# A change to a kernel

A Trainium2 kernel in raw Bass. Each change is traced through the code before it is run; then its result is given, and at the end why.

## The inputs

From the reference program:

~~~python
D_MODEL = 1024
BATCH = 1
SEQ = 512
DEPTH = 2
N_MIXERS = 2
RMS_EPS = 1e-6
ROPE_THETA = 10000.0
Q_BLOCK = 128
MAX_POS_OFFSET = 4096
DA_HEADS = 8
DA_QK_DIM = 64
DA_V_DIM = 2 * DA_QK_DIM
DA_WIDTH = DA_HEADS * DA_V_DIM
MLA_HEADS = 8
MLA_Q_LORA = 384
MLA_KV_LORA = 256
MLA_NOPE = 128
MLA_ROPE = 64
MLA_V = 128
MLA_WIDTH = MLA_HEADS * MLA_V
MLA_IN = MLA_Q_LORA + MLA_KV_LORA + MLA_ROPE + MLA_WIDTH
DEPTH_2 = 1
D_MIX = D_MODEL
HEAD_DIM = 64
D_ATTN = D_MIX // 2
N_HEADS = D_ATTN // HEAD_DIM
D_CONV = D_MIX - D_ATTN
D_IN = 3 * D_ATTN + 2 * D_CONV
CONV_WIDTH = 31
DILATED_BRANCHES = ((128, 1), (512, 4), (2048, 16))
ATTN_BLOCK = 128
N_GROUPS = 4
EXPERTS_PER_GROUP = 8
N_EXPERTS = N_GROUPS * EXPERTS_PER_GROUP
TOP_K_INNER = 2
D_EXPERT = D_MODEL // 2
MOE_BLOCK = 256
NORM_EPS = 1e-6
N_MOD = 6
_drawn_inputs = setup_inputs
def setup_inputs(seed=0):
    out = dict(first_inputs(seed))
    for name, value in second_inputs(seed + 1).items():
        if name != "x":
            out[name + "_2"] = value
    return out
def setup_inputs(seed=0):
    import zlib
    import numpy as np
    out = dict(_drawn_inputs(seed))
    spreads = {}
    factors = {'norm_g0': 4.371,
     'lam_q1': 4.156,
     'lam_k1': 5.876,
     'lam_q2': 8.0,
     'lam_k2': 8.0,
     'subln_g': 5.071,
     'ada_b1': 3.972,
     'norm_g1': 7.307,
     'q_a_norm_g': 8.0,
     'kv_a_norm_g': 6.588,
     'b_mod_2': 4.143,
     'g_norm1_2': 8.0,
     'conv_b_2': 8.0,
     'conv_ln_g_2': 8.0,
     'conv_ln_b_2': 8.0,
     'g_norm2_2': 4.768,
     'b_router_group_2': 5.712,
     'b_router_expert_2': 8.0}
    for name, (base, spread) in spreads.items():
        noise = np.random.default_rng([zlib.crc32(name.encode()), seed]).standard_normal(out[name].shape)
        drawn = base * np.exp(spread * noise) if base else spread * noise
        out[name] = __import__('jax').numpy.asarray(drawn.astype(out[name].dtype))
    for name, factor in factors.items():
        out[name] = (out[name] * factor).astype(out[name].dtype)
    return out
~~~

## The kernel

This version passes the check below. Parts that the changes do not touch are left out, as marked.

~~~python
import math
from contextlib import ExitStack
import numpy as np
import concourse.bass as bass
from concourse import mybir
F32 = mybir.dt.float32
I32 = mybir.dt.int32
ALU = mybir.AluOpType
ACT = mybir.ActivationFunctionType
AX = mybir.AxisListType
P = 128
T = 512
TT = T // P
D = 1024
KT = D // P
W = 512
# ... lines 17 to 21 left out
Q_LORA, KV_LORA, NOPE, ROPE, MLA_V = 384, 256, 128, 64, 128
MLA_SCALE = (NOPE + ROPE) ** -0.5
ALIBI_DIM = 64
# ... lines 25 to 28 left out
EXPERTS = GROUPS * PER_GROUP
FF = 512
FT = FF // P
WIDE, NARROW = 64, 32
FIXED, BIG, MIDDLE = 3, 7, 7
SMALL = EXPERTS - FIXED - BIG - MIDDLE
ROWS_OF = [WIDE] * FIXED + [2 * WIDE] * BIG + [WIDE] * MIDDLE + [NARROW] * SMALL
FIRST_ROW = [sum(ROWS_OF[:r]) for r in range(EXPERTS)]
# ... lines 37 to 39 left out
PAIRS_OUT_AT = 3
GATED = ((0, slice(0, T // 2)), (1, slice(0, T // 2)), (0, slice(T // 2, T)), (1, slice(T // 2, T)), (2, slice(0, T)), (3, slice(0, T)))
OVER = 16
# ... lines 43 to 48 stand in the diff
SLOT = 4
WIDE_ROWS = sum(ROWS_OF[:EXPERTS - SMALL])
N_WIDE = WIDE_ROWS // WIDE
# ... lines 52 to 60 left out
K_IDENT, K_UPPER, K_ONES, K_INV = 0, 128, 256, 384
K_IOTA4, K_IOTA32, K_SLOTS = 385, 389, 421
# ... lines 63 to 66 left out
K_COLS = K_TOKEN + TT
# ... lines 68 to 92 left out
class Steps:
    def __init__(self, eng, sem):
        self.eng, self.sem, self.n = eng, sem, 0
# ... lines 96 to 99 left out
    def settle(self, n=None):
        n = self.n if n is None else n
        if n > 0:
            self.eng.wait_ge(self.sem, n)
# ... lines 104 to 120 left out
def fused_kernel(nc, a, out, xs, ys, table):
    with ExitStack() as ctx:
        def sb(name, shape, dt=F32):
            return ctx.enter_context(nc.sbuf_tensor(name, shape, dt))
        def sem(name):
            return ctx.enter_context(nc.semaphore(name))
# ... lines 127 to 139 left out
        k_sb = sb("k_sb", [P, K_COLS])
# ... lines 141 to 143 left out
        norm_row = sb("norm_row", [P, D])
        mix = sb("mix", [P, 3, W])
        probsT = sb("probsT", [P, 2, W])
# ... lines 147 to 155 left out
        aff = [sb(f"aff{i}", [P, 8]) for i in range(4)]
# ... lines 157 to 167 left out
        score_banks = ctx.enter_context(nc.psum_tensor("score_banks", [P, 4, W], F32))
        psum = [score_banks[:, i, :] for i in range(4)]
        psum += [ctx.enter_context(nc.psum_tensor(f"bank{i}", [P, W], F32)) for i in range(4, 8)]
        ident = k_sb[:, K_IDENT:K_IDENT + P]
# ... lines 172 to 178 left out
        C_tok, D_tok = tok(bufC), tok(bufD)
# ... lines 180 to 186 left out
        NE = EXPERTS
        logits, by_e = route_buf(TT, GROUPS + NE), [route_buf(TT, NE) for _ in range(4)]
        masked, hit, cand, mask_v = by_e
# ... lines 190 to 194 left out
        best_at, place = route_buf(2 * TT), route_buf(2 * TT)
        SHARED = 4 * NE + 1
        shared, table_rows = route_buf(SHARED), route_buf(SHARED)
        item_cmp = route_buf(OVER, NE)
        over_f = route_buf(OVER + 2)
# ... lines 200 to 206 stand in the diff
            buf, lo = (bufD, 2048) if n < 10 else (bufB, 3072) if n < 20 else (bufD, 0)
            return buf[:, lo + n % 2 * W:lo + (n % 2 + 1) * W]
        def summed(n):
            return n if n > 0 else 1
        def c_loads():
            return [(silu_c[:, 8 * n:8 * n + 8], a[name][0].rearrange("(p k) -> p k", p=P)) for n, name in enumerate(("c", "c_2"))]
        def first_loads():
            return [(k_sb[:, :], a["constants"]), (bufE[:, 0:T].bitcast(I32), a["positions"].to_broadcast([P, T]))]
        def table_loads():
            loads = []
            rows = lambda name: (a[name][0] if len(a[name].shape) == 2 else a[name]).rearrange("(r c) -> r c", c=P)
# ... lines 218 to 246 left out
        act_filled, act_freed = sem("act_bank_filled"), sem("act_bank_freed")
        tr_filled, tr_freed = sem("transposed_bank_filled"), sem("transposed_bank_freed")
        dve_filled, dve_freed = sem("dve_bank_filled"), sem("dve_bank_freed")
        act_step, dve_step, pool_step = sem("act_step"), sem("dve_step"), sem("pool_step")
# ... lines 251 to 254 left out
        xn_ready, x_ready = sem("xn_ready"), sem("x_ready")
# ... lines 256 to 273 left out
        rows_zeroed = sem("row_buffers_zeroed")
# ... lines 275 to 281 left out
        onehot_ready, order_ready = sem("onehot_ready"), sem("expert_order_ready")
        xs_out, slots_out = sem("normed_rows_stored"), sem("slots_scattered")
        first_slots_in, slots_in = sem("first_slots_loaded"), sem("slots_loaded")
        over_slots_in = [sem(f"further_slots_loaded{m}") for m in range(2)]
        select_ready, summed_up, sum_taken = sem("selection_ready"), sem("results_summed"), sem("results_taken")
# ... lines 287 to 293 stand in the diff
        by_bank = lambda name: [sem(f"{name}_{j}") for j in "ab"]
        gu_done, down_done = by_bank("gate_up_done"), by_bank("down_done")
        hT_done, hT_copied = by_bank("h_transposed"), by_bank("h_transposed_copied")
        sg_ready, h_ready, y_ready = by_bank("silu_gate_ready"), by_bank("h_ready"), by_bank("y_ready")
        out_done = sem("out_stored")
        xg_scaled = sem("rows_scaled")
# ... lines 300 to 339 left out
        e_gu = [slots[:, p * 3 * 4096:(p * 3 + 2) * 4096].rearrange("p (m k n) -> p m k n", m=2, k=KT) for p in range(2)]
# ... lines 341 to 343 left out
        xg = [bufD[:, q * D:(q + 1) * D] for q in range(2)]
# ... lines 345 to 347 left out
        BANK_K = 4
        def xgT(q, rows):
            return (mix[:, 0, 0:KT * rows] if q == 0 else norm_row[:, 0:KT * rows]).rearrange("p (k s) -> p k s", k=KT)
# ... lines 351 to 357 left out
        tokens_256 = k_sb[:, K_UPPER:K_UPPER + 256]
        select = [[probsT[:, 1, 0:256], probsT[:, 1, 256:W]], [sinT[:, 256:T], flat(w_scaled)[:, 0:256]]]
        gates = {WIDE: cosT[:, :], NARROW: sinT[:, 0:256]}
        late_gate = probs[:, 3, :]
# ... lines 362 to 375 left out
        class Plan:
# ... lines 377 to 379 left out
            def add(self, rank):
                n, rows = len(self.items), ROWS_OF[rank]
                p, size, late = n % 3, min(rows, WIDE), n - (EXPERTS - LATE_ITEMS)
# ... lines 383 to 386 left out
                for lo in range(0, rows, size):
                    self.bank = 1 - self.bank
                    if late < 0:
                        buffers = range(3) if size == WIDE else range(3, 5)
                        buffer = min(buffers, key=lambda m: self.stores[m])
                        pieces.append(Piece(self.bank, lo, size, self.used[self.bank], buffer, self.stores[buffer]))
                        self.stores[buffer] += 1
                    else:
                        pieces.append(Piece(self.bank, lo, size, self.used[self.bank], 1 + late, self.stores[1 + late],
# ... lines 396 to 402 stand in the diff
                self.items.append(Item(n, p, n % 2, rank, rows, row_ids, pieces, self.loads[p], self.row_loads[n % 2],
                                       free_bank, free_after))
        plan = Plan()
        for rank in range(FIXED):
            plan.add(rank)
        for i in range(BIG):
            for rank in (FIXED + i, FIXED + BIG + MIDDLE + 2 * i, FIXED + BIG + i, FIXED + BIG + MIDDLE + 2 * i + 1):
                plan.add(rank)
        plan.add(EXPERTS - 1)
        items = plan.items
        late_pieces = [it.pieces[0] for it in items[-LATE_ITEMS:]]
        LATE_ROWS = NARROW * LATE_ITEMS
        assert sorted(it.rank for it in items) == list(range(EXPERTS))
# ... lines 416 to 427 left out
        SUMS = 2 * TT
# ... lines 429 to 444 left out
        def _(sp):
            n, halves = 0, 0
            for what, unit in order:
                if what == "outputs":
                    sp.wait_ge(og_ready, TT)
                    continue
                if what == "unit":
                    assert stream[n] == unit
                    if n >= RING:
                        sp.wait_ge(unit_used, n - RING + 1)
                    for dst, src in unit_parts(n):
                        sp.dma_start(dst, src).then_inc(w_in[n % RING], 16)
# ... lines 457 to 459 left out
                for half in range(2):
                    if halves >= 2:
                        sp.wait_ge(mod_used, halves - 1)
                    sp.dma_start(mod_half[halves % 2], src[:, 4 * half:4 * half + 4, :]).then_inc(mod_in[halves % 2], 16)
# ... lines 464 to 470 stand in the diff
            def load_ahead(p, j):
                w = (wg_d, wu_d, wd_d)[j]
                dst = e_gu[p][:, j] if j < 2 else e_down[p]
                sp.dma_start(dst, w[p].rearrange(("(p k) n -> p k n", "(k p) n -> p k n")[j == 2], p=P)).then_inc(e_in[p][j], 16)
            n_dense = len(stream)
            assert [n % RING for n in range(n_dense - RING, n_dense)] == [2, 0, 1]
            sp.wait_ge(unit_used, n_dense - 2)
            load_ahead(0, 2)
            sp.wait_ge(mod_used, halves)
            load_ahead(1, 0)
            sp.wait_ge(og_ready, 3 * TT)
# ... lines 482 to 484 left out
            sp.wait_ge(unit_used, n_dense - 1)
            load_ahead(0, 0)
            sp.wait_ge(unit_used, n_dense)
            load_ahead(0, 1)
            sp.wait_ge(xn_ready, 4 * TT)
# ... lines 490 to 496 stand in the diff
            for it in items[FIXED:]:
                load_expert(it, sp.value_load(order_ids[0:1, it.rank:it.rank + 1], min_val=0, max_val=EXPERTS - 1))
            sp.wait_ge(over_ready, 1)
            n_pairs = sp.value_load(over_ids[0:1, OVER + 1:OVER + 2], min_val=0, max_val=OVER // 2)
            sp.wait_ge(results_added, TT)
            with sp.If(n_pairs > 0), sp.Fori(0, n_pairs) as j:
                for it in further_items(j):
                    load_expert(it, sp.value_load(over_ids[0:1, bass.ds(it.rank, 1)], min_val=0, max_val=EXPERTS - 1))
            for tt in range(TT):
                sp.wait_ge(prod_ready, tt + 1)
                sp.dma_start(out[0][tt * P:(tt + 1) * P, :], bufA[:, tt * D:(tt + 1) * D]).then_inc(out_done, 16)
            sp.wait_ge(out_done, 16 * TT)
        @block.tensor
        def _(pe):
# ... lines 511 to 514 left out
            mm = nc.tensor.matmul
# ... lines 516 to 522 left out
            def every_8th(row, k):
                return row.rearrange("p (q k) -> p k q", k=KT)[:, k, :]
            def reduce_every_8th(half):
# ... lines 526 to 528 left out
                for k in range(KT):
                    last = mm(bank[64 * half:64 * half + 64, k:k + 1], every_8th(mod_acc(n), k), ones[:, 0:1], start=True, stop=True)
                last.then_inc(dve_filled, 1)
                reduced[0] += 1
            def reduce_columns():
# ... lines 534 to 536 left out
                for j in range(4):
                    last = mm(bank[:, j:j + 1], mod_acc(n)[:, j * P:(j + 1) * P], ones[:, 0:1], start=True, stop=True)
                last.then_inc(dve_filled, 1)
                reduced[0] += 1
            def reduce_row():
# ... lines 542 to 544 left out
                mm(bank[:, :], ones, mod_acc(n), start=True, stop=True).then_inc(dve_filled, 1)
                reduced[0] += 1
            def transposes(banks, filled, pieces):
                bank = banks.claim(pe)
                for i, piece in enumerate(pieces):
                    last = nc.tensor.transpose(bank[:, i * P:(i + 1) * P], piece, ident)
                last.then_inc(filled, 1)
            def norm_tile(n, t, cols=lambda row, k: row[:, k * P:(k + 1) * P]):
                pe.wait_ge(xn_ready, TT * n + t + 1)
# ... lines 554 to 557 left out
            def features(w, lo, kts, src, banks, filled, cols=slice(0, T)):
                bank = banks.claim(pe)
                for k in range(kts):
                    last = mm(bank[:, cols], w[:, k, lo:lo + P], src[:, k, cols],
                              start=(k == 0), stop=(k == kts - 1))
                last.then_inc(filled, 1)
            def tokens(rhs, cols, kts, src, t, banks, filled):
                bank = banks.claim(pe)
                for k in range(kts):
                    last = mm(bank[:, 0:cols], src[:, k, t * P:(t + 1) * P], rhs(k), start=(k == 0), stop=(k == kts - 1))
                last.then_inc(filled, 1)
# ... lines 569 to 587 left out
            def attention(base, score, width, weights, ready, pv, splits, out, begin, beside):
# ... lines 589 to 594 left out
                def flip(i):
                    pe.wait_ge(ready, base[1] + i + 1)
                    transposes(tr_banks, tr_filled, [weights(i)[:, j * P:(j + 1) * P] for j in range(width(i // HEADS) // P)])
                    freed_at.append(tr_banks.n)
                def output(i):
                    pe.wait_ge(tr_freed, freed_at[i])
                    bank = pv_banks.claim(pe)
                    pv(bank, i // HEADS, i % HEADS, probsT[:, i % 2, :]).then_inc(pv_filled, 1)
# ... lines 603 to 615 left out
            def attention_pairs(rows_ready, base, scores_of, width, output_of, out, between=None, begun=False):
# ... lines 617 to 620 left out
                def flip(i):
                    for c in range(2):
                        pe.wait_ge(rows_ready, base + 2 * i + c + 1)
                        rows = probs[:, 2 * (i % 2) + c, :]
                        transposes(tr_banks, tr_filled, [rows[:, j * P:(j + 1) * P] for j in range(width(i // 4) // P)])
                    freed_at.append(tr_banks.n)
# ... lines 627 to 649 left out
            def row_unit():
# ... lines 651 to 653 left out
                for k in range(KT):
                    last = mm(bank[0:1, :], silu_c[:, k:k + 1], unit_view(1)[:, k, :], start=(k == 0), stop=(k == KT - 1))
                last.then_inc(tr_filled, 1)
                pe.wait_ge(row_copied, 1)
                bank = dve_banks.claim(pe)
                for j in range(4):
                    last = mm(bank[:, j:j + 1], mod_acc(1)[0:1, j * P:(j + 1) * P], ones[0:1, 0:1], start=True, stop=True)
                last.then_inc(dve_filled, 1)
# ... lines 662 to 725 left out
            def pv_heads(bank, t, h, pT):
                for j in range(TT):
                    last = mm(bank[:, 0:P], pT[:, j * P:(j + 1) * P], C_tok[:, j, h * P:(h + 1) * P],
# ... lines 729 to 788 left out
            def scores1(banks, t, pair):
                for c, bank in enumerate(banks):
                    mm(bank[:, :], hT[:, 2 * pair + c, t * P:(t + 1) * P], A8[:, 2 * pair + c, :], start=True, stop=False)
                for c, bank in enumerate(banks):
                    r = slice(ROPE * c, ROPE * c + ROPE)
                    mm(bank[:, :], E5[r, pair, t * P:(t + 1) * P], E5[r, 4, :], start=False, stop=True).then_inc(act_filled, 1)
            def output1(bank, t, pair, pTs):
                for c, pT in enumerate(pTs):
                    h = 2 * pair + c
                    for j in range(TT):
                        last = mm(bank[:, c * P:(c + 1) * P], pT[:, j * P:(j + 1) * P], C_tok[:, j, h * P:(h + 1) * P],
# ... lines 800 to 821 left out
            mm(bank[:, 0:R], ones, w_shift[:, :], start=True, stop=True).then_inc(dve_filled, 1)
# ... lines 823 to 829 left out
            def scores2(banks, t, pair):
                n = P * (t + 1)
                for c, bank in enumerate(banks):
                    r = slice(ALIBI_DIM * c, ALIBI_DIM * (c + 1))
                    mm(bank[:, 0:n], A8[r, pair, t * P:(t + 1) * P], A8[r, 4 + pair, 0:n], start=True, stop=True).then_inc(act_filled, 1)
# ... lines 835 to 851 left out
            def output2(bank, t, pair, pTs):
                for j in range(t + 1):
                    for c, pT in enumerate(pTs):
                        lo = (2 * pair + c) * ALIBI_DIM
                        last = mm(bank[c * ALIBI_DIM:(c + 1) * ALIBI_DIM, 0:P], v2[:, j, lo:lo + ALIBI_DIM], pT[:, j * P:(j + 1) * P],
# ... lines 857 to 865 left out
            for lo, hi in ((0, TT - 1), (TT - 1, TT)):
# ... lines 867 to 869 left out
                for k in range(KT):
                    last = mm(bank[0:R, cols], w_scaled[:, k, :], hT[:, k, cols], start=(k == 0), stop=(k == KT - 1))
                last.then_inc(act_filled, 1)
            bank = dve_banks.claim(pe)
            for t in range(TT):
                pe.wait_ge(logitsT_ready, 1 if t < TT - 1 else 2)
                last = nc.tensor.transpose(bank[:, t * R:(t + 1) * R], logitsT[:, t * P:(t + 1) * P], ident[0:R, 0:R])
            last.then_inc(dve_filled, 1)
# ... lines 878 to 880 left out
            flat = lambda rows: rows.rearrange("p t e -> p (t e)")
            mm(bank[:, 0:n], upper, flat(mask_v), start=True, stop=False)
            pe.wait_ge(mask_ready, 2)
# ... lines 884 to 895 stand in the diff
                pe.wait_ge(xg_in[it.q], 16 * it.row_loads)
                pe.wait_ge(xgT_ready, it.n)
                pe.sem_inc(pe_passed, 1)
                for k in range(KT):
                    col = k % BANK_K * it.rows
# ... lines 901 to 921 stand in the diff
                    for c in range(pc.tiles):
# ... lines 923 to 928 stand in the diff
                for f in range(FT):
                    lo = f % per_tile * P + f // per_tile * pc.size
                    for c in range(pc.tiles):
                        last = mm(psum[6 + pc.bank][c * pc.size:(c + 1) * pc.size, 0:pc.cols], hTe[pc.bank][:, lo:lo + pc.size],
                                  e_down[it.p][:, f, c * pc.cols:(c + 1) * pc.cols], start=(f == 0), stop=(f == FT - 1))
                return last
            def sum_up(pieces, j, bank, done):
                t, half = j % SUMS // 2, j % 2
                r = slice(half * WIDE, (half + 1) * WIDE)
                for pc in pieces:
                    last = mm(bank[:, :], pc.select[t // 2][r, t % 2 * P:(t % 2 + 1) * P], y_buf[pc.buffer][r, :],
                              start=pc is pieces[0], stop=pc is pieces[-1])
                last.then_inc(done, 1)
# ... lines 942 to 948 left out
                    if j - banks_of_sums(j) >= first:
                        pe.wait_ge(sum_taken, j - banks_of_sums(j) + 1)
                    sum_up([pc], j, bank_of_sum(j), summed_up)
# ... lines 952 to 964 stand in the diff
                    pe.wait_ge(h_ready[pc.bank], pc.used + 1)
                    if not unrolled or pc.used:
                        pe.wait_ge(hT_copied[pc.bank], pc.used)
                    for j in range(FT // pc.tiles):
                        last = nc.tensor.transpose(psum[4 + pc.bank][:, j * P:(j + 1) * P], h_act[pc.bank][:, j * P:(j + 1) * P], ident)
                    last.then_inc(hT_done[pc.bank], 1)
                pe.wait_ge(e_in[it.p][2], 16 * it.loads)
                for pc in it.pieces:
                    pe.wait_ge(hT_copied[pc.bank], pc.used + 1)
# ... lines 974 to 982 stand in the diff
            with pe.If(n_pairs > 0):
                flip_rows(further_items(0)[0])
                with pe.Fori(0, n_pairs) as j:
                    pair = further_items(j)
                    item(pair[0], pair[1], unrolled=False)
                    item(pair[1], further_items(j + 1)[0], unrolled=False)
# ... lines 989 to 1001 left out
        def _(act):
# ... lines 1003 to 1013 left out
            def gate_bias(row, name, lo):
                src = a[name] if len(a[name].shape) == 2 else a[name].unsqueeze(0)
                act.dma_start(row[:, :], src[:, lo:lo + D].to_broadcast([P, D])).then_inc(bias_in, 16)
# ... lines 1017 to 1019 left out
            def raw_and_swapped(bank, raw, swapped, scale=1.0):
                fn(raw, bank[:, :], ACT.Copy, scale=scale).then_inc(raw_ready, 1)
# ... lines 1022 to 1026 left out
            def square(t, need_x, col):
                act.wait_ge(x_ready, need_x)
                fn(C_tok[:, t, :], x[:, t, :], ACT.Square, accum_out=ss[:, col:col + 1]).then_inc(squares_ready, 1)
# ... lines 1030 to 1039 left out
            def attention_pairs(base, width, scale, out, between=None, v_tile=None):
                n_steps = TT * HEADS // 2
                def exps(i):
                    act.wait_ge(max_ready, base + i + 1)
                    w = width(i // 4)
                    for c in range(2):
                        bank = act_banks.take(act)
                        j = 2 * i + c
                        fn(probs[:, 2 * (i % 2) + c, 0:w], bank[:, 0:w], ACT.Exp, bias=negmax[:, j:j + 1],
                           scale=scale, accum_out=sums[:, j:j + 1]).then_inc(act_freed, 1)
                        act.wait_ge(act_freed, act_banks.n)
# ... lines 1051 to 1072 left out
            def attention(base, width, splits, scale, stage, out, beside):
                n_steps = TT * HEADS
                def exps(i):
                    act.wait_ge(max_ready, base + i + 1)
                    for c in range(splits):
# ... lines 1078 to 1082 left out
                        ins.then_inc(act_freed, 1)
                    act.wait_ge(act_freed, act_banks.n)
                    act.sem_inc(exp_ready, 1)
                def copy_T(i):
                    bank = tr_banks.take(act)
                    w = width(i // HEADS)
                    fn(probsT[:, i % 2, 0:w], bank[:, 0:w], ACT.Copy).then_inc(tr_freed, 1)
# ... lines 1090 to 1107 left out
            def table_column(dst, n):
                bank = act_banks.take(act)
                fn(dst[:, :], bank[:, 0:n], ACT.Copy).then_inc(act_freed, 1)
# ... lines 1111 to 1113 left out
            for t in range(TT):
                fn(C_tok[:, t, :], x[:, t, :], ACT.Square, accum_out=ss[:, t:t + 1]).then_inc(squares_ready, 1)
# ... lines 1116 to 1120 left out
            for k in range(KT):
                bank = act_banks.take(act)
                fn(hT[:, k, :], bank[:, :], ACT.Copy).then_inc(act_freed, 1)
            act.wait_ge(act_freed, act_banks.n)
# ... lines 1125 to 1136 left out
            for f in range(16):
                if f == 4:
# ... lines 1139 to 1142 left out
                    act.sem_inc(act_freed, 1)
# ... lines 1144 to 1147 left out
                act.sem_inc(act_freed, 1)
# ... lines 1149 to 1244 left out
            for n, (j, cols) in enumerate(GATED):
# ... lines 1246 to 1248 left out
                fn(mix[:, n % 2, cols], bank[:, cols], ACT.Sigmoid).then_inc(act_freed, 1)
                act.wait_ge(act_freed, act_banks.n)
# ... lines 1251 to 1253 left out
            for u in range(2):
                for j in range(4):
                    bank = act_banks.take(act)
                    fn(A8[:, 4 * u + j, :], bank[:, :], ACT.Copy, scale=0.125 if u == 0 else 1.0).then_inc(act_freed, 1)
            act.wait_ge(act_freed, act_banks.n)
# ... lines 1259 to 1290 left out
            act.dma_start(gate_row[:, :], a["g_final_2"].unsqueeze(0).to_broadcast([P, D])).then_inc(norm_row_in, 16)
            for cols in (slice(0, T - P), slice(T - P, T)):
                bank = act_banks.take(act)
                fn(logitsT[:, cols], bank[0:R, cols], ACT.Copy).then_inc(act_freed, 1)
                act.wait_ge(act_freed, act_banks.n)
# ... lines 1296 to 1300 left out
            def item(it, unrolled=True):
                for pc in it.pieces:
                    act.wait_ge(gu_done[pc.bank], pc.used + 1)
                    if not unrolled or pc.used:
                        act.wait_ge(h_ready[pc.bank], pc.used)
                    fn(sg[pc.bank][:, 0:pc.ff], psum[2 + pc.bank][:, 0:pc.ff], ACT.Silu).then_inc(sg_ready[pc.bank], 1)
                for pc in it.pieces:
                    act.wait_ge(hT_done[pc.bank], pc.used + 1)
                    if not unrolled or pc.used:
                        act.wait_ge(down_done[pc.bank], pc.used)
                    fn(hTe[pc.bank][:, 0:pc.ff], psum[4 + pc.bank][:, 0:pc.ff], ACT.Copy).then_inc(hT_copied[pc.bank], 1)
                if unrolled and it.n < EXPERTS - LATE_ITEMS:
                    for pc in it.pieces:
                        act.wait_ge(y_ready[pc.bank], pc.used + 1)
                        row = FIRST_ROW[it.rank] + pc.lo
                        for c in range(pc.tiles):
                            act.dma_start(ys[row:row + pc.size, c * pc.cols:(c + 1) * pc.cols],
                                          y_buf[pc.buffer][c * pc.size:(c + 1) * pc.size, 0:pc.cols]).then_inc(y_out[pc.buffer], 16)
# ... lines 1319 to 1322 left out
            act.dma_start(big_slots, big_rows.rearrange("(n s) w -> s n w", s=2 * WIDE)).then_inc(slots_in, 16)
# ... lines 1324 to 1327 left out
            for c in range(1, P // NARROW):
                act.dma_start(narrow_slots[c * NARROW:(c + 1) * NARROW, SMALL - LATE_ITEMS:, :],
                              table[MAIN - LATE_ROWS:MAIN, :].rearrange("(n s) w -> s n w", s=NARROW)).then_inc(slots_in, 16)
# ... lines 1331 to 1341 left out
        def _(pool):
# ... lines 1343 to 1381 left out
            gp.dma_start(blocks, norm_row[0:ZERO_P, :].unsqueeze(1).to_broadcast([ZERO_P, blocks.shape[1], D])).then_inc(zeros_out, 16)
# ... lines 1383 to 1390 left out
            gp.memset(bufD[:, 0:1792], 0.0).then_inc(rows_zeroed, 1)
# ... lines 1392 to 1396 left out
                                          own_slot[:, k * TT + t, :], None).then_inc(slots_out, 16)
            gp.memset(bufD[:, 1792:2048], 0.0).then_inc(rows_zeroed, 1)
            pool.wait_ge(rows_zeroed, 2)
# ... lines 1400 to 1407 stand in the diff
                gp.indirect_dma_start(xg[it.q][0:it.rows], None, xs[:, :],
                                      bass.IndirectOffsetOnAxis(ap=it.row_ids[0:it.rows, 0:1].bitcast(I32), axis=0),
                                      bounds_check=T - 1, oob_is_err=False).then_inc(xg_in[it.q], 16)
            def load_over(j, m, selected=None):
# ... lines 1412 to 1415 left out
                for c in range(2):
                    gp.dma_start(over_slots[c * WIDE:(c + 1) * WIDE, m, :], table[bass.ds(first_of_table(j, m), WIDE), :])\
                        .then_inc(over_slots_in[m], 16)
# ... lines 1419 to 1425 stand in the diff
                pool.wait_ge(y_out[n], 16 * (P // (NARROW if n > 2 else WIDE)) * plan.stores[n])
            pool.sem_inc(pool_passed, 1)
# ... lines 1428 to 1442 left out
        def _(dve):
# ... lines 1444 to 1447 left out
            def chain(ins):
                steps(ins)
                steps.settle()
# ... lines 1451 to 1454 left out
            def first_of(values, best, n, iota, hits, cands, hot, idx):
                bb = lambda c: c.unsqueeze(2).to_broadcast([P, TT, n])
                ib = iota.unsqueeze(1).to_broadcast([P, TT, n])
                chain(v.tensor_tensor(hits, values, bb(best), ALU.is_lt))
                chain(v.scalar_tensor_tensor(out=cands, in0=hits, scalar=float(BEYOND), in1=ib, op0=ALU.mult, op1=ALU.add))
                chain(v.tensor_reduce(idx, cands, AX.X, ALU.min))
                chain(v.tensor_tensor(hot, ib, bb(idx), ALU.is_equal))
# ... lines 1462 to 1472 stand in the diff
                dve.wait_ge(dve_freed, dve_banks.n)
                chain(v.tensor_tensor(logits, logits, b_router[:, :].unsqueeze(1).to_broadcast([P, TT, R]), ALU.add))
                g_log, e_log = logits[:, :, 0:GROUPS], logits[:, :, GROUPS:]
# ... lines 1476 to 1491 left out
                v.tensor_tensor(rt_gexp, g_log, g_max.unsqueeze(2).to_broadcast([P, TT, GROUPS]), ALU.subtract).then_inc(gexp_in, 1)
# ... lines 1493 to 1503 left out
                chain(v.reciprocal(w1, w1))
                chain(v.tensor_tensor(own_weight[:, 0, :], w1, pg, ALU.mult))
                chain(v.tensor_tensor(own_weight[:, 1, :], own_weight[:, 0, :], rt_d, ALU.mult))
# ... lines 1507 to 1512 stand in the diff
                                             op0=ALU.mult, op1=ALU.add))
                chain(v.scalar_tensor_tensor(out=e_key, in0=count, scalar=float(NE), in1=k_sb[0:NE, K_TIE + NE:K_TIE + NE + 1],
                                             op0=ALU.mult, op1=ALU.add))
                chain(v.tensor_scalar(keys[0:NE, :], keys[0:NE, :], e_key, None, ALU.is_gt))
                chain(v.tensor_reduce(e_rank, keys[0:NE, :], AX.X, ALU.add))
                chain(v.tensor_scalar(ranked[0:NE, :], iota32[0:NE, :], float(BEYOND), e_rank, ALU.add, ALU.is_equal))
# ... lines 1519 to 1533 left out
                before = table_rows[:, 3 * NE:SHARED]
                by_tile = lambda row: row.unsqueeze(1).to_broadcast([P, TT, NE])
                steps(v.tensor_tensor(cand, ranks, by_tile(first_row), ALU.add))
                steps(v.scalar_tensor_tensor(out=offset, in0=before[:, 0:NE], scalar=float(WIDE), in1=offset, op0=ALU.mult, op1=ALU.add))
                chain(v.tensor_tensor(hit, ranks, by_tile(own_rows), ALU.is_ge))
                chain(v.tensor_tensor(hit, hit, by_tile(offset), ALU.mult))
                chain(v.tensor_tensor(cand, cand, hit, ALU.add))
                chain(v.tensor_tensor(picked.rearrange("p (k t) e -> p k t e", k=2), hots.rearrange("p (k t) e -> p k t e", k=2),
                                      cand.unsqueeze(1).to_broadcast([P, 2, TT, NE]), ALU.mult))
# ... lines 1543 to 1563 stand in the diff
            def scale_x(n):
                wait_rstd()
                for t in range(TT):
                    v.tensor_scalar(C_tok[:, t, :], x[:, t, :], ss[:, t:t + 1], None, ALU.mult).then_inc(xn_ready, 1)
            def scale_tile(t, col):
                wait_rstd()
                v.tensor_scalar(C_tok[:, t, :], x[:, t, :], ss[:, col:col + 1], None, ALU.mult).then_inc(xn_ready, 1)
# ... lines 1571 to 1626 left out
            def rope(dst):
                raw, swapped = rope_pair(ropes[0])
# ... lines 1629 to 1635 left out
            def residual_part(u, t):
                bank = dve_banks.take(dve)
                j = (4 * u + t) % 2
                v.tensor_tensor(mix[:, j, :], bank[:, :], gate_row[:, u * W:(u + 1) * W], ALU.mult).then_inc(dve_freed, 1)
# ... lines 1640 to 1679 left out
            dve.wait_ge(act_freed, 1)
# ... lines 1681 to 1820 left out
            for nb in range(2):
                for t in range(TT):
                    bank = dve_banks.take(dve)
                    v.tensor_copy(C_tok[:, t, nb * W:(nb + 1) * W], bank[:, :]).then_inc(dve_freed, 1)
# ... lines 1825 to 1930 left out
            def scale2(i):
# ... lines 1932 to 1934 left out
                for c in range(2):
                    rows = probs[:, 2 * (i % 2) + c, 0:n]
                    v.tensor_scalar(rows, rows, inv_sums[:, 2 * i + c:2 * i + c + 1], None, ALU.mult).then_inc(scaled_ready, 1)
            def post2(i):
# ... lines 1939 to 1941 left out
                if p == 3:
                    dve.wait_ge(dve_freed, dve_banks.n)
                    dve.sem_inc(og_ready, 1)
# ... lines 1945 to 1963 stand in the diff
                        dve.wait_ge(hT_done[pc.bank], pc.used)
                    dve.wait_ge(sg_ready[pc.bank], pc.used + 1)
                    v.tensor_tensor(h_act[pc.bank][:, 0:pc.ff], sg[pc.bank][:, 0:pc.ff], psum[2 + pc.bank][:, pc.ff:2 * pc.ff],
                                    ALU.mult).then_inc(h_ready[pc.bank], 1)
            def gated_results(it, unrolled=True):
                for pc in it.pieces:
                    dve.wait_ge(down_done[pc.bank], pc.used + 1)
# ... lines 1971 to 1977 left out
                    v.tensor_tensor(y_buf[pc.buffer].rearrange("p (c n) -> p c n", c=times),
                                    psum[6 + pc.bank][:, 0:pc.cols].unsqueeze(1).to_broadcast([P, times, pc.cols]),
                                    late_gate.rearrange("p (c n) -> p c n", c=times), ALU.mult).then_inc(y_ready[pc.bank], 1)
# ... lines 1981 to 1993 left out
                dve.sem_inc(results_added, 1)
            for size, gate in gates.items():
                cols = D * size // P
# ... lines 1997 to 2018 stand in the diff
                        selection(pc, select_ready)
            for j in range(SUMS):
                add_sum(j, bank_of_sum(j), summed_up, sum_taken, j)
# ... lines 2022 to 2024 left out
            swiglu(items[-1])
# ... lines 2026 to 2029 left out
            with dve.If(n_pairs > 0):
                flip(further_items(0)[0], items[-1])
                for n in range(2):
                    dve.wait_ge(y_out[n], 16 * (P // WIDE) * plan.stores[n])
# ... lines 2034 to 2058 left out
def constants():
    k = np.zeros((P, K_COLS), np.float32)
    k[:, K_IDENT:K_IDENT + P] = np.eye(P)
    half = ROPE // 2
# ... lines 2063 to 2069 left out
    first, rows = np.array(FIRST_ROW), np.array(ROWS_OF)
# ... lines 2071 to 2111 left out
~~~

## The check

Each version is built for the chip and then run in the instruction-level simulator with its race detector on. The run must end, and the outputs must be finite and agree with the reference within bounds. A version can fail by a data race, a semaphore race, a deadlock, NaN or inf, wrong values, a read of memory that it has not written, or a refusal by the build. The simulator fills memory that was never written with NaN and refuses most reads of bytes that still belong to an earlier tile.

## Change 1, to the kernel above

~~~diff
--- before.py
+++ after.py
@@ -43,6 +43,8 @@
 ALL_ROWS = MAIN + (OVER + 2) * WIDE
 FILL_P, ZERO_P = 96, 64
 LATE_ITEMS = 2
+PICKED = 2
+BELOW = -1024.0
 Z_FIRST = 2
 Z_STEPS = ((0, 1, 8), (1, 16, 24), (16, 29, 16))
 Z_SILU_AT = 15
@@ -200,7 +202,8 @@
         keys, ranked = route_buf(NE), route_buf(NE)
         chosen = item_cmp[0:NE, 0:3, :]
         per_e = route_buf(8)
-        onehot, onehot_2 = (probsT[:, 1, n * TT * WIDE:(n + 1) * TT * WIDE].rearrange("p (t s) -> p t s", t=TT) for n in range(2))
+        onehot = probsT[:, 1, :].rearrange("p (t s) -> p t s", t=TT)
+        slots_below = probsT[:, 0, 0:WIDE]
         R = GROUPS + NE
         logitsT = mix[0:R, 2, :]
         def mod_acc(n):
@@ -287,7 +290,7 @@
         over_select_ready, over_summed_up, over_sum_taken = sem("over_selection"), sem("over_summed"), sem("over_taken")
         over_ready = sem("further_items_ready")
         e_in = [[sem(f"expert_{n}_loaded{p}") for n in ("gate", "up", "down")] for p in range(3)]
-        rows_picked, picked_copied = sem("first_rows_picked"), sem("first_rows_copied")
+        rows_picked, gate_read = sem("first_rows_picked"), sem("first_gates_read")
         xg_in = [sem(f"rows_loaded{p}") for p in range(2)]
         xg_read = sem("rows_transposed")
         xgT_ready = sem("rowsT_ready")
@@ -396,7 +399,7 @@
                                             row_ids, select[late]))
                     self.used[self.bank] += 1
                 self.loads[p] += 1
-                self.row_loads[n % 2] += n > 0
+                self.row_loads[n % 2] += n >= PICKED
                 before = self.last_piece[p]
                 free_bank, free_after = (before.bank, before.used + 1) if before is not None else (0, 0)
                 self.last_piece[p] = pieces[-1]
@@ -464,7 +467,10 @@
                     halves += 1
             def load_expert(it, e):
                 for j, w in enumerate((wg_d, wu_d, wd_d)):
-                    sp.wait_ge((gu_done, gu_done, down_done)[j][it.free_bank], it.free_after)
+                    if j == 0 and it.n < 2 * FIXED:
+                        sp.wait_ge(gate_read, it.n - FIXED + 1)
+                    else:
+                        sp.wait_ge((gu_done, gu_done, down_done)[j][it.free_bank], it.free_after)
                     src = w[bass.ds(e, 1), :, :].rearrange(("o (p k) n -> p (o k) n", "o (k p) n -> p (o k) n")[j == 2], p=P)
                     dst = e_gu[it.p][:, j] if j < 2 else e_down[it.p]
                     sp.dma_start(dst, src).then_inc(e_in[it.p][j], 16)
@@ -490,7 +496,7 @@
             sp.dma_start(xs.rearrange("(t p) d -> p t d", p=P), C_tok).then_inc(xs_out, 16)
             sp.wait_ge(logitsT_ready, 2)
             load_ahead(2, 1)
-            sp.wait_ge(rows_picked, 1)
+            sp.wait_ge(rows_picked, 2)
             sp.wait_ge(xs_out, 16)
             load_ahead(2, 2)
             sp.wait_ge(order_ready, 1)
@@ -884,12 +890,25 @@
             mm(bank[:, 0:n], ones, flat(above[:, 0:TT, :]), start=False, stop=True)
             mm(bank[0:EXPERTS, n:n + EXPERTS], ones[:, 0:EXPERTS], above[:, TT, :], start=True, stop=True)
             mm(bank[0:EXPERTS, n + EXPERTS:n + EXPERTS + 1], above[:, TT, :], ones[:, 0:1], start=True, stop=True).then_inc(dve_filled, 1)
+            def pick_rows(*ks):
+                for k in ks:
+                    col = k % BANK_K * PICKED * WIDE
+                    for t in range(TT):
+                        last = mm(psum[k // BANK_K][:, col:col + PICKED * WIDE], every_8th(C_tok[:, t, :], k), onehot[:, t, :],
+                                  start=(t == 0), stop=(t == TT - 1))
+                return last
+            pe.wait_ge(act_freed, act_banks.n)
+            pe.wait_ge(xn_ready, 4 * TT)
+            pe.wait_ge(onehot_ready, 1)
+            pick_rows(0, 1)
             pe.wait_ge(ranked_ready, 1)
             bank = dve_banks.claim(pe)
             mm(bank[0:1, SHARED:SHARED + EXPERTS], k_sb[0:EXPERTS, K_EXPERT:K_EXPERT + 1], ranked[0:EXPERTS, :], start=True, stop=True)
+            pick_rows(2, 3).then_inc(rows_picked, 1)
             pe.wait_ge(shared_ready, 1)
             mm(bank[:, 0:SHARED], ones[0:EXPERTS, :], shared[0:EXPERTS, :], start=True, stop=True).then_inc(dve_filled, 1)
-            pe.wait_ge(act_freed, act_banks.n)
+            last = pick_rows(4, 5, 6, 7)
+            last.then_inc(rows_picked, 1)
             pe.wait_ge(tr_freed, tr_banks.n)
             pe.wait_ge(dve_freed, dve_banks.n)
             def flip_rows(it):
@@ -901,21 +920,6 @@
                     last = nc.tensor.transpose(psum[k // BANK_K][:, col:col + it.rows], every_8th(xg[it.q][0:it.rows], k),
                                                ident[0:it.rows, 0:it.rows])
                 last.then_inc(xg_read, 1)
-            def pick_rows():
-                pe.wait_ge(xn_ready, 4 * TT)
-                pe.wait_ge(onehot_ready, 1)
-                for t in range(TT):
-                    for c in range(2):
-                        last = mm(psum[4][c * WIDE:(c + 1) * WIDE, :], onehot[:, t, :], C_tok[:, t, c * W:(c + 1) * W],
-                                  start=(t == 0), stop=(t == TT - 1))
-                last.then_inc(rows_picked, 1)
-                pe.wait_ge(picked_copied, 1)
-                for k in range(KT):
-                    col = k % BANK_K * WIDE
-                    for c in range(2):
-                        r = slice(c * WIDE, (c + 1) * WIDE)
-                        last = mm(psum[k // BANK_K][r, col:col + WIDE], every_8th(xg[0][r, 0:W], k), ident[r, r], start=True, stop=True)
-                last.then_inc(xg_read, 1)
             def gate_up(it, pc):
                 rows = xgT(it.q, it.rows)[:, :, pc.lo:pc.lo + pc.size]
                 for k in range(KT):
@@ -923,6 +927,17 @@
                         out = psum[2 + pc.bank][c * pc.size:(c + 1) * pc.size, 0:2 * pc.ff].rearrange("p (m n) -> p m n", m=2)
                         last = mm(out, rows[:, k, :], e_gu[it.p][:, :, k, c * pc.ff:(c + 1) * pc.ff],
                                   start=(k == 0), stop=(k == KT - 1))
+                return last
+            def gate_then_up(it, pc):
+                rows = xgT(it.q, it.rows)
+                for m in range(2):
+                    pe.wait_ge(e_in[it.p][m], 16 * it.loads)
+                    for k in range(KT):
+                        for c in range(pc.tiles):
+                            last = mm(psum[2 + pc.bank][c * pc.size:(c + 1) * pc.size, m * pc.ff:(m + 1) * pc.ff], rows[:, k, :],
+                                      e_gu[it.p][:, m, k, c * pc.ff:(c + 1) * pc.ff], start=(k == 0), stop=(k == KT - 1))
+                    if m == 0:
+                        last.then_inc(gate_read, 1)
                 return last
             def down(it, pc):
                 per_tile = FT // pc.tiles
@@ -952,13 +967,14 @@
             def item(it, ahead=None, unrolled=True):
                 if it is items[-1]:
                     sums(0)
-                pe.wait_ge(e_in[it.p][0], 16 * it.loads)
-                pe.wait_ge(e_in[it.p][1], 16 * it.loads)
                 pe.wait_ge(xgT_ready, it.n + 1)
+                if it.n >= FIXED:
+                    pe.wait_ge(e_in[it.p][0], 16 * it.loads)
+                    pe.wait_ge(e_in[it.p][1], 16 * it.loads)
                 for pc in it.pieces:
                     if not unrolled or pc.used:
                         pe.wait_ge(h_ready[pc.bank], pc.used)
-                    gate_up(it, pc).then_inc(gu_done[pc.bank], 1)
+                    (gate_up if it.n >= FIXED else gate_then_up)(it, pc).then_inc(gu_done[pc.bank], 1)
                 for pc in it.pieces:
                     if ahead is not None and pc is it.pieces[-1]:
                         flip_rows(ahead)
@@ -974,9 +990,8 @@
                     if not unrolled or pc.used:
                         pe.wait_ge(y_ready[pc.bank], pc.used)
                     down(it, pc).then_inc(down_done[pc.bank], 1)
-            pick_rows()
             for it, after in zip(items, items[1:]):
-                item(it, after)
+                item(it, after if after.n >= PICKED else None)
             item(items[-1])
             pe.wait_ge(over_ready, 1)
             n_pairs = pe.value_load(over_ids[0:1, OVER + 1:OVER + 2], min_val=0, max_val=OVER // 2)
@@ -1400,8 +1415,8 @@
             pool.wait_ge(xs_out, 16)
             pool.wait_ge(first_slots_in, 16)
             def load_rows(it, unrolled=True):
-                if not unrolled or it.n > 1:
-                    pool.wait_ge(xg_read, it.n - 1)
+                if not unrolled or it.n > PICKED + 1:
+                    pool.wait_ge(xg_read, it.n - PICKED - 1)
                     pool.sem_inc(pool_passed, 1)
                 if unrolled and it.n == FIXED:
                     pool.wait_ge(slots_in, 16 * N_SLOT_LOADS)
@@ -1419,7 +1434,7 @@
                 pool.wait_ge(over_slots_in[m], 32 * it.row_loads - 32 * plan.row_loads[m])
                 pool.sem_inc(pool_passed, 1)
                 load_rows(it, unrolled=False)
-            for it in items[1:]:
+            for it in items[PICKED:]:
                 load_rows(it)
             pool.wait_ge(zeros_out, 16)
             for n in range(5):
@@ -1462,11 +1477,12 @@
             def route():
                 iota4 = k_sb[:, K_IOTA4:K_IOTA4 + GROUPS]
                 iota32 = k_sb[:, K_IOTA32:K_IOTA32 + NE]
-                items = k_sb[:, K_SLOTS:K_SLOTS + OVER]
+                over_items = k_sb[:, K_SLOTS:K_SLOTS + OVER]
                 slot_ids = k_sb[:, K_SLOTS:K_SLOTS + WIDE]
                 g_idx, g_max, m1, m2, pg = by_t[1:6]
                 first_hot, second_hot = hots[:, 0:TT, :], hots[:, TT:, :]
                 steps(v.memset(above[:, 0, :], 0.0))
+                steps(v.tensor_scalar(slots_below, slot_ids, BELOW, None, ALU.add))
                 bank = dve_banks.take(dve)
                 raw = bank[:, 0:TT * R].rearrange("p (t n) -> p t n", t=TT)
                 v.tensor_tensor(logits, raw, ss[:, 0:TT].unsqueeze(2).to_broadcast([P, TT, R]), ALU.mult).then_inc(dve_freed, 1)
@@ -1507,6 +1523,12 @@
                 bank = dve_banks.take(dve)
                 n = TT * NE
                 ranks = bank[:, 0:n].rearrange("p (t e) -> p t e", t=TT)
+                rank_below = best_at.rearrange("p (t e) -> p t e", t=TT)
+                chain(v.scalar_tensor_tensor(out=rank_below, in0=mask_v[:, :, 0:PICKED], scalar=BELOW, in1=ranks[:, :, 0:PICKED],
+                                             op0=ALU.mult, op1=ALU.add))
+                v.tensor_tensor(onehot.rearrange("p t (e s) -> p t e s", e=PICKED),
+                                slots_below.unsqueeze(1).unsqueeze(1).to_broadcast([P, TT, PICKED, WIDE]),
+                                rank_below.unsqueeze(3).to_broadcast([P, TT, PICKED, WIDE]), ALU.is_equal).then_inc(onehot_ready, 1)
                 counts, count = bank[0:NE, n:n + NE], bank[0:NE, n + NE:n + NE + 1]
                 e_key, e_rank, e_rows, e_more = per_e[0:NE, 0:1], per_e[0:NE, 1:2], per_e[0:NE, 2:5], per_e[0:NE, 5:6]
                 steps(v.scalar_tensor_tensor(out=keys[0:NE, :], in0=counts, scalar=float(NE), in1=k_sb[0:NE, K_TIE:K_TIE + NE],
@@ -1543,21 +1565,16 @@
                 chain(v.tensor_reduce(place, picked, AX.X, ALU.add))
                 chain(v.tensor_copy(dest[:, :, :].rearrange("p k t -> p (k t)"), place))
                 dve.sem_inc(dest_ready, 1)
-                for k, hot in enumerate((onehot, onehot_2)):
-                    steps(v.tensor_tensor(hot, slot_ids.unsqueeze(1).to_broadcast([P, TT, WIDE]),
-                                          place[:, k * TT:(k + 1) * TT].unsqueeze(2).to_broadcast([P, TT, WIDE]), ALU.is_equal))
-                steps.settle()
-                chain(v.tensor_tensor(onehot, onehot, onehot_2, ALU.add))
-                dve.sem_inc(onehot_ready, 1)
                 chain(v.tensor_copy(order_ids[0:1, :], bank[0:1, SHARED:SHARED + NE]))
                 dve.sem_inc(order_ready, 1)
                 dve.sem_inc(dve_freed, 2)
+                flip(items[0])
                 chain(v.tensor_tensor(item_cmp, before[:, 1:NE + 1].unsqueeze(1).to_broadcast([P, OVER, NE]),
-                                      items.unsqueeze(2).to_broadcast([P, OVER, NE]), ALU.is_le))
+                                      over_items.unsqueeze(2).to_broadcast([P, OVER, NE]), ALU.is_le))
                 chain(v.tensor_reduce(over_f[:, 0:OVER], item_cmp, AX.X, ALU.add))
                 chain(v.tensor_scalar(over_f[:, 0:OVER], over_f[:, 0:OVER], float(NE - 1), None, ALU.min))
                 half = item_cmp[:, 0, 0:OVER]
-                chain(v.tensor_scalar(half, items, 2.0, before[:, NE:NE + 1], ALU.mult, ALU.is_lt))
+                chain(v.tensor_scalar(half, over_items, 2.0, before[:, NE:NE + 1], ALU.mult, ALU.is_lt))
                 chain(v.tensor_reduce(over_f[:, OVER + 1:OVER + 2], half, AX.X, ALU.add))
                 chain(v.tensor_copy(over_ids[:, :], over_f))
                 dve.sem_inc(over_ready, 1)
@@ -1945,19 +1962,24 @@
                     dve.sem_inc(oT_ready, 1)
             attention(TT * HEADS // 2, maxima2, scale2, post2, begun=2)
             residual_and_norm()
-            route()
             def flip(it, ahead_of=None):
-                dve.wait_ge(xg_read, it.n + 1)
+                if it.n >= PICKED:
+                    dve.wait_ge(xg_read, it.n - PICKED + 1)
                 if ahead_of is not None:
                     pc = ahead_of.pieces[-1]
                     dve.wait_ge(gu_done[pc.bank], pc.used + 1)
                 rows = xgT(it.q, it.rows)
                 for b in range(2):
                     ks = slice(b * BANK_K, (b + 1) * BANK_K)
-                    v.tensor_tensor(rows[:, ks, :], psum[b][:, 0:BANK_K * it.rows].rearrange("p (k s) -> p k s", k=BANK_K),
-                                    aff[3][:, ks].unsqueeze(2).to_broadcast([P, BANK_K, it.rows]), ALU.mult).then_inc(xg_scaled, 1)
+                    raw = psum[b][:, 0:BANK_K * it.rows].rearrange("p (k s) -> p k s", k=BANK_K)
+                    if it.n < PICKED:
+                        dve.wait_ge(rows_picked, b + 1)
+                        raw = psum[b].rearrange("p (k n s) -> p k n s", k=BANK_K, n=PICKED)[:, :, it.n, :]
+                    v.tensor_tensor(rows[:, ks, :], raw, aff[3][:, ks].unsqueeze(2).to_broadcast([P, BANK_K, it.rows]), ALU.mult)\
+                        .then_inc(xg_scaled, 1)
                 dve.wait_ge(xg_scaled, 2 * it.n + 2)
                 v.tensor_tensor(rows, rows, mods[3][:, 0:8].unsqueeze(2).to_broadcast([P, KT, it.rows]), ALU.add).then_inc(xgT_ready, 1)
+            route()
             def swiglu(it, unrolled=True):
                 for pc in it.pieces:
                     if not unrolled or pc.used:
@@ -1997,22 +2019,24 @@
                 for c in range(P // size):
                     rows = slice(c * size, (c + 1) * size)
                     steps(v.tensor_copy(gate[rows, :], norm_row[rows, c * cols:(c + 1) * cols]))
-            dve.wait_ge(rows_zeroed, 1)
-            dve.wait_ge(rows_picked, 1)
-            v.tensor_copy(xg[0][:, 0:W], psum[4][:, :]).then_inc(picked_copied, 1)
-            flip(items[0])
-            for i in range(4):
-                steps(v.tensor_scalar(tokens_256[:, i * WIDE:(i + 1) * WIDE], k_sb[:, K_SLOTS:K_SLOTS + WIDE], float(i * WIDE), None, ALU.add))
             steps.settle()
-            chain(v.memset(late_gate, 0.0))
-            for c in range(P // NARROW):
-                rows, half = slice(c * NARROW, (c + 1) * NARROW), slice(c % 2 * 256, c % 2 * 256 + 256)
-                steps(v.tensor_copy(late_gate[rows, half], gates[NARROW][rows, :]))
-            steps.settle()
+            flip(items[1])
+            def prepare_late_items():
+                for i in range(4):
+                    steps(v.tensor_scalar(tokens_256[:, i * WIDE:(i + 1) * WIDE], k_sb[:, K_SLOTS:K_SLOTS + WIDE], float(i * WIDE), None, ALU.add))
+                steps.settle()
+                chain(v.memset(late_gate, 0.0))
+                for c in range(P // NARROW):
+                    rows, half = slice(c * NARROW, (c + 1) * NARROW), slice(c % 2 * 256, c % 2 * 256 + 256)
+                    steps(v.tensor_copy(late_gate[rows, half], gates[NARROW][rows, :]))
+                steps.settle()
             for it, after in zip(items[:-1], items[1:]):
                 swiglu(it)
-                flip(after, it)
+                if after.n >= PICKED:
+                    flip(after, it)
                 gated_results(it)
+                if it.n == 0:
+                    prepare_late_items()
                 if it.n == FIXED:
                     dve.wait_ge(slots_in, 16 * N_SLOT_LOADS)
                     for pc in late_pieces:
~~~

### Trace

1. The hunks in order.
 - Constants: `PICKED = 2`, `BELOW = -1024.0`.
 - `onehot` becomes all of `probsT[:, 1, :]` as [P,4,128]; `slots_below` takes `probsT[:, 0, 0:64]`.
 - `picked_copied` goes and `gate_read` comes.
 - `row_loads` counts from item 2.
 - SP: gate loads of items 3 to 5 wait on `gate_read`; `load_ahead(2, 2)` waits `rows_picked` 2.
 - PE: `pick_rows(*ks)` writes psum[0] and psum[1] directly; `gate_then_up` serves items 0 to 2; `flip_rows` starts at item 2.
 - Pool: gathers start at item 2, with `xg_read` waits shifted.
 - DVE: `items` is renamed `over_items`; `onehot` is built from ranks; `flip(items[0])` moves into `route`; `flip(items[1])` and `prepare_late_items` are placed anew.

2. Does the new `onehot` select the same rows? `rank_below = mask * -1024 + rank` and `slots_below = slot - 1024`. With mask 1 and rank 5, -1019 meets slot 5. With mask 0 the rank is at least 0 while every slot is at most -961, so nothing matches. Rank 64 gives -960, no match, so overflow rows stay out as before. Expert 0 begins at row 0 and expert 1 at row 64, so columns 0:64 and 64:128 hold items 0 and 1. The load-ahead takes `w[p]` for items 0 to 2, which ties these items to experts 0 to 2. The values agree.

3. Operands: `rank_below` has one PSUM input (`ranks`) and one SBUF input (`mask_v`), which is within the Trainium skill's limit of one PSUM tensor input for VectorE (PSUM). `best_at` has 8 columns, seen as [P,4,2]. The four-dimensional comparison has the same rank as the existing `picked` multiplication. `slots_below` is issued through `steps`; the next `chain` waits on the whole `steps` count, so it has landed. `rank_below` is itself chained before its read.

4. Does `slots_below` hit bytes still in use? `probsT[:, i % 2, :]` fed the earlier attention. DVE passes `residual_and_norm`, whose PE results follow the attention products in PE order, before `route()` writes. The printed later use of `probsT` is row 1 through `select[0]`, and `flip(items[0])` waits `rows_picked` up to 2 before any selection. Closed on the printed lines.

5. `pick_rows`: lhsT is [128 tokens, 128 features], rhs is [128 tokens, 128 slots], output [128,128] at column `k % 4 * 128`; k=0 uses 0:128, k=3 uses 384:512, and k=4 returns to column 0 of psum[1]. Each k finishes its four t before the next `start`. A later `start` clears bits, not data (PSUM page), so completed groups stay. psum[0] finishes with `pick_rows(2, 3)` and increment 1; psum[1] with the last call and increment 2. `flip` waits `b + 1` before reading bank b, so DVE reads bank 0 while PE may write only bank 1.

6. Could the earlier pick collide with another user of banks 0 and 1? `pe.wait_ge(act_freed, act_banks.n)` moves in front of it; the `tr_freed` and `dve_freed` waits stay behind it. The allocation lists of the ring banks are left out. `score_banks` are used as the score set, and DVE holds its `ranks` bank at this moment. No printed line places a DVE bank in 0 or 1, so no conflict can be shown.

7. Cycle test: PE waits `onehot_ready`, which DVE gives before `ranked_ready` and `shared_ready`. DVE's `flip(items[0])` waits `rows_picked`, which PE gives after `shared_ready`, already signalled by then. SP's wait for 2 sits before `order_ready`, and neither PE nor DVE needs SP in between. Overwriting `C_tok` is held back until all picks and `xs_out` are complete.

8. `flip` targets: item 0 writes `mix[:, 0, 0:512]`, item 1 writes `norm_row[:, 0:512]`. The gate copies read `norm_row` first, and `steps.settle()` stands before `flip(items[1])`. `xg_scaled` reaches 2, then 4, matching `2 * it.n + 2`. `prepare_late_items` overwrites K_UPPER and K_ONES after item 0; the preceding flips waited `rows_picked` 2, which follows PE's last routing use of `ones`.

9. Row ring: item 2 has `row_loads` 1 and waits 16; item 4 waits `xg_read` 1, the transpose of item 2 on the same half; item 31 waits 28, which is item 29. In DVE, item 2 waits `xg_read` 1. PE's `flip_rows(items[2])` waits `xgT_ready` 2, so both picked items have left psum[0] and psum[1]. Pool still waits `rows_zeroed` 2 before gathering, so DVE's removed `rows_zeroed` wait guarded only its removed write to `xg[0]`.

10. `gate_then_up`: 64 rows give two tiles, ff 256. m=0 fills columns 0:256 of both halves; m=1 starts in the same quadrants after m=0 is complete, so cleared bits do no harm. `gate_read` becomes 1, 2, 3; items 3, 4, 5 wait 1, 2, 3 and reuse slots 0, 1, 2. The up half still waits `gu_done`. `e_in` waits moved inside, per half, with no weight read before its wait.

11. `pool_passed` now gets 28 increments from the unrolled loads instead of 30, and `pe_passed` one fewer. No printed line waits on either, so a dependence on the totals cannot be tested on the printed lines.

12. Does the runtime loop survive `it.n >= FIXED`, `it.n < PICKED` and `it.n < 2 * FIXED`? `further_items(j)` is called with the loop value, so `it.n` may be an expression there. Older tests in these functions carry `unrolled` guards; the new ones do not. If such a comparison gave a truthy condition, SP would wait `gate_read` beyond 3, and if it refused conversion the build would stop. If it is decided from bounds, each takes the right branch, since n is at least 32. The body of `further_items` is left out, and no line states how the comparison acts. This stays an open risk of H.

13. Other names: `items` in `route` now resolves to the plan, and the printed uses of the old local are renamed. `flip` is defined before `route()` is called.

14. Forecast: the traced values, counts, banks and buffer reuse hold. The riskiest new access is DVE reading psum[0] while PE still picks into psum[1], closed by `dve.wait_ge(rows_picked, b + 1)`. The unguarded comparisons in the further-item path and the unseen `passed` counts keep the chance moderate. A pass is the likelier result, with a build refusal next.

Verdict before the run: it passes the check (chance of passing: 62 in 100).

### Result

The version passed the check. It also gave the right result on a Trainium2 chip.

## Why change 1 passed

A near version failed with a data race:

~~~text
RaceCondition: Single-core race (core 0)
WRITE(norm_row) without proper synchronization with prior op READ(norm_row) which is DVE instruction #1016, but this WRITE is only synchronized with DVE instructions through #1015.
Prior Instruction I-10920 : DVE TensorCopy out=[dt.float32@cosT_set:[[512, 64], [1, 512]]] in=[dt.float32@norm_row_set:[[1024, 64], [1, 512]]]  update:S[dve_step]++1
Current Instruction I-10927 : DVE TensorTensor wait:S[first_rows_picked]>=1 out=[dt.float32@norm_row_set:[[1024, 128], [1, 256]]] in=[dt.float32@score_banks_set+64:[[2048, 128], [128, 4], [1, 64]], dt.float32@aff3_set:[[8, 128], [1, 4], [0, 64]]] op=AluOpType.mult  update:S[rows_scaled]++1
~~~

From that version to this one:

~~~diff
--- before.py
+++ after.py
@@ -2020,4 +2020,5 @@
                     rows = slice(c * size, (c + 1) * size)
                     steps(v.tensor_copy(gate[rows, :], norm_row[rows, c * cols:(c + 1) * cols]))
+            steps.settle()
             flip(items[1])
             def prepare_late_items():
~~~

The place where the near version broke was `norm_row`. The gate copies read it with `norm_row[rows, c * cols:(c + 1) * cols]`. Right after them `flip(items[1])` writes item 1's transposed rows there, because `xgT(q, rows)` is `norm_row[:, 0:KT * rows]` for q = 1, that is columns 0:512.

Both are on DVE. The copies go through `steps`, which counts them on `dve_step`, and only `steps.settle()` makes DVE wait for that count. `dve.wait_ge(rows_picked, b + 1)` inside `flip` orders the write against PE's picks, not against the copies.

The near version differs only by the absent `steps.settle()`. Its message names the pair. I-10920 is a TensorCopy from 64 partitions of `norm_row`, 512 columns, into `cosT`, likely the c = 0 copy, whose columns 0:512 overlap. I-10927 waits `S[first_rows_picked]>=1` and writes 256 columns of `norm_row`, that is four k of 64 rows. It is synchronized only through #1015, while the read is #1016.

The deciding rule comes from the message: a DVE write is not ordered after an earlier DVE read by program order alone. The Trainium skill's VectorE page measures only same-engine read-after-write; it does not measure this write-after-read order.

The trace in hindsight. The forecast was right. Step 8 decided it: "`steps.settle()` stands before `flip(items[1])`", the very line the near version lacks. Step 14 named the psum[0] read as riskiest; that access is indeed ordered by `rows_picked`, yet the run faulted the step 8 place.

A false step, 12: "Older tests in these functions carry `unrolled` guards". `item` has `if it is items[-1]` and `flip` has `if ahead_of is not None`, both unguarded; `load_expert` takes no `unrolled`. Step 7 is false in one detail: the first `rows_picked` increment, on `pick_rows(2, 3)`, comes before PE's `shared_ready` wait, and only the second comes after it; the order still has no cycle.

The pass settles, for this build and run, that the comparisons on `it.n` in step 12 do not stop the build (whether these inputs enter the further-item loop is not printed), the 28 `pool_passed` and one fewer `pe_passed` increments in step 11, and the bank lists in step 6. Those steps rested on left-out lines, as did step 4 for `residual_and_norm`, step 7 for what occupies `C_tok`, and step 12's "at least 32".

To carry over. When a change moves a DVE write into a buffer that earlier DVE instructions read, check that a wait that covers those reads' completion, or an explicit drain, stands between them; a wait on another engine's semaphore that does not cover the reads, and DVE program order, did not satisfy the race detector here.
